# Hybrid gated-linear-attention and pooling layer with top-4 mixture of 32 experts

A Trainium2 kernel in Tile, and a series of changes to it. Each change is traced through the code, then its result is given.

The kernel runs gated linear attention and a pooling branch over 1024 tokens, then routes each token to 4 of 32 experts. Each expert has 128 main slots, and some have one or two remainder blocks of 32 rows. Per expert, `gu_chunk` forms gate and up sums in PSUM, `act` applies the activation, `prep_a` transposes the result, and `dn_chunk` with `finish_e` multiplies by the down weights and scatters into `acc` (the last expert goes to `final_out` instead). The FP32 products of the main slots are taken as three matmuls on high and low parts, and in iteration `e` the down pass of expert `e - 1` follows the gate and up pass of expert `e`. Tile generates the semaphores and slot waits, `T.strict` pins the TensorE order in the expert loop, and a run-time loop handles overflow blocks.

## The inputs

The reference program's inputs, by name, type and shape:

~~~text
x: float32 [1, 1024, 1024]
c: float32 [1, 1024]
ctx: float32 [1, 256, 1024]
c_ctx: float32 [1024]
w_ada: float32 [1, 1024, 6144]
b_ada: float32 [1, 6144]
norm_mix_w: float32 [1, 1024]
norm_mlp_w: float32 [1, 1024]
w_in: float32 [1, 1024, 2080]
w_gk_f: float32 [1, 16, 256]
b_gk_f: float32 [1, 256]
w_gk_b: float32 [1, 16, 256]
b_gk_b: float32 [1, 256]
gla_norm_w: float32 [1, 128]
w_pool: float32 [1, 4, 128, 128]
pool_scale: float32 [1, 512]
w_out: float32 [1, 1024, 1024]
w_router: float32 [1, 1024, 32]
b_router: float32 [1, 32]
w_gu: float32 [1, 32, 1024, 2048]
b_gu: float32 [1, 32, 2048]
w_down: float32 [1, 32, 1024, 1024]
b_down: float32 [1, 32, 1024]
final_norm_w: float32 [1024]
~~~

## The kernel

This version passes the check below. Parts that the changes do not touch are left out, as marked.

~~~python
from contextlib import ExitStack
import numpy as np
import concourse.bass as bass
import concourse.tile as tile
from concourse import mybir
from concourse._compat import with_exitstack
F32 = mybir.dt.float32
F32R = mybir.dt.float32r
BF16 = mybir.dt.bfloat16
I32 = mybir.dt.int32
U32 = mybir.dt.uint32
AF = mybir.ActivationFunctionType
ALU = mybir.AluOpType
PSUM = bass.MemoryType.PSUM
ET = mybir.EngineType
P = 128
D = 1024
KT = D // P
NTOK = 1024
NCTX = 256
NT = NTOK // P
GW = 64
NE = 32
TOPK = 4
EPS = 1e-6
CAP0 = 128
CAPR = 32
NREM = 16
CAP = CAP0 + 2 * CAPR
PAD = CAP
NROW = NTOK + PAD
MAXBLK = 32
WINDOWS = (2, 4, 8, 16)
# ... lines 34 to 37 left out
        def cnt(n):
            p = np.arange(n)
            return np.clip(p + hi + 1, 0, n) - np.clip(p - lo, 0, n)
# ... lines 41 to 44 left out
def tile_hybrid_layer(ctx: ExitStack, tc: tile.TileContext, x, c, ctx_in, c_ctx, w_ada, b_ada, norm_mix_w,
# ... lines 46 to 54 left out
    V, S, G = nc.vector, nc.scalar, nc.gpsimd
    def dump(name, ap):
        if name in dbg:
            nc.sync.dma_start(dbg[name], ap)
    class InOrder:
        strict = False
        def matmul(self, *a, **k):
            i = nc.tensor.matmul(*a, **k)
            if self.strict:
                tc.keep_in_program_order(i)
        def transpose(self, *a, **k):
            i = nc.tensor.transpose(*a, **k)
            if self.strict:
                tc.keep_in_program_order(i)
    T = InOrder()
    def ld(dst, src):
        tc.keep_in_program_order(nc.sync.dma_start(dst, src))
    def pool(name, **kw):
        return tc.tile_pool(name=name, bufs=kw.pop("bufs", 1), reuse_waits="tile", **kw)
# ... lines 74 to 81 left out
    RS = [ringp.tile([P, 2048], F32, name=f"ring{i}") for i in range(3)]
    mix = mp.tile([P, 8192], F32, name="mix")
    MS = [mix[:, 2048 * i:2048 * i + 2048] for i in range(4)]
    poolT = mix[:, 0:4096].rearrange("p (g t) -> p g t", g=4)
    def o_tile(t):
        return mix[:, 4096 + 512 * t:4608 + 512 * t]
    ti = MS[3][:, 1024:1152].bitcast(I32)
    G.iota(ti, pattern=[[1, P]], base=0, channel_multiplier=-1)
    tms = cp.tile([P, P], F32, name="tms")
    V.tensor_copy(tms, ti)
    ident = cp.tile([P, P], F32, name="ident")
    V.tensor_scalar(ident, tms, 0.0, None, op0=ALU.is_equal)
    ones = cp.tile([P, P], F32, name="ones")
    V.memset(ones, 1.0)
    nhalf = cp.tile([P, 8], F32, name="nhalf")
    V.memset(nhalf, -0.5)
    ax = cp.tile([P, 2, KT], F32, name="ax")
    shx = cp.tile([P, 2, KT], F32, name="shx")
    def rstd_of(dst, ss, n):
        w = ss.shape[-1]
        V.tensor_scalar(ss, ss, 1.0 / n, EPS, op0=ALU.mult, op1=ALU.add)
        G.tensor_tensor(dst, ss, nhalf[:, :w], op=ALU.pow)
    pinned = [False]
    def split(hl, src, eng=V):
        S.activation(hl[:, 0], src, AF.Copy)
        i = eng.tensor_tensor(hl[:, 1], src, hl[:, 0].bitcast(F32), op=ALU.subtract)
        if pinned[0]:
            tc.keep_in_program_order(i)
    def mm3(o, lh, ll, rh, rl, start, stop):
        T.matmul(o, lh, rh, start=start, stop=False)
        T.matmul(o, lh, rl, start=False, stop=False)
        T.matmul(o, ll, rh, start=False, stop=stop)
    mixer = ExitStack()
    hp = mixer.enter_context(pool("hp"))
    hi = hp.tile([P, KT, 512], F32R, name="hi")
    lo = hp.tile([P, KT, 512], F32R, name="lo")
    hlp = mixer.enter_context(pool("hlp", bufs=3))
    gp = mixer.enter_context(pool("gp"))
    qT = gp.tile([P, 2, NTOK], F32, name="qT", tag="qT")
    kT = gp.tile([P, 2, NTOK], F32, name="kT")
    vr = gp.tile([P, NT, 512], F32, name="vr")
    wsg = gp.tile([P, NT, 512], F32, name="wsg")
    r2 = gp.tile([P, 640], F32, name="r2")
    wnc = gp.tile([P, 1], F32, name="wnc")
    wrp = gp.tile([P, 2, KT, 32], F32R, name="wrp", tag="wrp")
# ... lines 127 to 129 left out
    def rows_of(buf, i):
        return buf[:, 2 * i:2 * i + 2].rearrange("p a n -> p (a n)")
    def x_rows(t):
        h, j = divmod(t, 4)
        if h == 0:
            return rows_of(vr if j < 2 else wsg, j % 2)
        return rows_of(wsg if j < 2 else vr, 2 + j % 2)
# ... lines 137 to 140 left out
    def bank(tag):
        return ps.tile([P, 512], F32, name="p" + tag, tag=tag, bufs=4 if tag == "a" else 2)
# ... lines 143 to 149 left out
    def add_ada0(q, i):
        src = wad[:, 4 * i:4 * i + 4, 0:2048].rearrange("p k (s n) -> p k s n", s=2)
        items.append(dict(kind="a0", load=[(lambda s, g=g: s.rearrange("p (s k n) -> p s k n", k=4, s=2)[:, g],
                                            src[:, :, g, q * 256:q * 256 + 256]) for g in range(2)]))
    def add_ada(g, k):
        items.append(dict(kind="ada", load=[(lambda s: s, wad[:, k, g * 2048:g * 2048 + 2048])]))
    def add_w(w, k0, c0, n):
        per = 1024 // n
        for u in range(2):
# ... lines 159 to 162 left out
    C_Q, C_K, C_V, C_G, C_R, C_P = 0, 256, 512, 1024, 1536, 1568
    ada_seq = [(g, k) for g in (1, 2) for k in range(KT)]
    aseq = iter(ada_seq)
    def add_adas(n):
        for g, k in [next(aseq) for _ in range(n)]:
            add_ada(g, k)
# ... lines 169 to 191 left out
    PU = (6, 7)
    RTILES = RS + [MS[2]]
    HL = {}
# ... lines 195 to 210 left out
    def done(i):
        items[i]["done"] = True
        pump()
    def split_to(n):
        while st_["split"] < min(n, len(units)):
# ... lines 216 to 218 left out
            if st_["split"] == len(units) - 1:
                hl = gp.tile([P, 2, 1024], F32R, name="hl3", tag="qT")
            else:
                hl = hlp.tile([P, 2, 1024], F32R, name="hl", tag="hl")
# ... lines 223 to 277 left out
    def later(n, fn):
        todo.append((tick[0] + n, fn))
    def ticked():
        tick[0] += 1
        for it in [t for t in todo if t[0] <= tick[0]]:
            todo.remove(it)
            it[1]()
    def flush(n=999):
        end = tick[0] + n
        while any(t[0] <= end for t in todo):
            ticked()
    cc = ip.tile([P, 2, KT], F32, name="cc")
# ... lines 290 to 302 left out
    cs_ = ip.tile([P, 2, KT], F32, name="cs_")
# ... lines 304 to 309 left out
    c24 = ip.tile([P, 24], F32, name="c24")
# ... lines 311 to 314 left out
    HA = dbg.get('HA', 0)
    rsx = ip.tile([P, 4], F32, name="rsx")
    def norm_rows(xt, keep=None, known=False):
        rs = tp.tile([P, 1], F32, name="rs", tag="rs", bufs=4) if keep is None else rsx[:, keep:keep + 1]
        if not known:
            junk = tp.tile([P, 512], F32, name="junk", tag="full")
            ss = tp.tile([P, 1], F32, name="ss", tag="ss", bufs=4)
# ... lines 322 to 324 left out
    def hidden_k(rows, which, k):
# ... lines 326 to 329 left out
        full = tp.tile([P, 512], F32, name="full", tag="full")
# ... lines 331 to 337 left out
    def ada0(q):
# ... lines 339 to 348 left out
        rows = tp.tile([P, 512], F32, name="rows", tag="full")
# ... lines 350 to 355 left out
        def bc(off):
            return c24[:, off + 2 * q:off + 2 * q + 2, None].to_broadcast([P, 2, 2])
# ... lines 358 to 364 left out
    def ada_chunk(n):
# ... lines 366 to 374 left out
        if k == KT - 1:
# ... lines 376 to 378 left out
            rows = tp.tile([P, 512], F32, name="rows", tag="full")
            S.activation(rows, pg, AF.Copy)
            nc.gpsimd.dma_start(modd[4 * (g - 1):4 * g], rows[0:P:32])
    def proj_r(n, outs):
        pr = bank("a")
        for k in range(KT):
            mm3(pr[:32, :n], wrh[:, k], wrl[:, k], hi[:, k, :n], lo[:, k, :n], k == 0, k == KT - 1)
        for b, src, dst in outs:
            V.tensor_copy(r2[b:b + 32, dst], pr[:32, src])
    q16 = 1.0 / 16.0
    cum = kp.tile([P, 2, 136], F32, name="cum")
    msk = kp.tile([P, 2, P], U32, name="msk")
    wgk = kp.tile([P, 512], F32, name="wgk")
    at = [kp.tile([P, 2, 2, P], F32, name=f"at{d}") for d in range(2)]
    st8 = [kp.tile([P, 2, P], F32, name=f"S{d}") for d in range(2)]
# ... lines 394 to 423 left out
    L = [dict() for _ in steps]
    seen = set()
    def operands(j):
        d, t, lat = steps[j]
        if lat:
            return d, t, lat, kT, vr, r2[64 * (t // 4):64 * (t // 4) + 33, (t % 4) * P:(t % 4 + 1) * P], \
                64 * (t // 4), slice(t * P, (t + 1) * P)
        return d, t, lat, kcT, vcr, r2[64 * t:64 * t + 33, 512:640], 64 * t, slice(t * P, (t + 1) * P)
    def s_gate(j):
# ... lines 433 to 436 left out
        gl = wk.tile([P, 256], F32, name="gl", tag="gl")
# ... lines 438 to 442 left out
    def s_cum(j):
# ... lines 444 to 449 left out
        kt = wk.tile([P, 2, P], F32, name="kt", tag="kt")
        es = wk.tile([P, 2, 6], F32, name="es", tag="es", bufs=4)
        S.activation(kt, bm[:, :, :P], AF.Exp, scale=-1.0)
        if lat:
            qt = wk.tile([P, 2, P], F32, name="qt", tag="qt", bufs=3)
# ... lines 455 to 461 left out
    def s_rows(j):
# ... lines 463 to 467 left out
        kr = wk.tile([P, 256], F32, name="kr", tag="kr")
# ... lines 469 to 483 left out
    def s_state(j):
# ... lines 485 to 497 left out
        def f_us(b):
            us = wk.tile([P, 2, P], F32, name="us", tag="us")
            for p in range(2):
                S.activation(us[:, p], pU[b][:, p * P:(p + 1) * P], AF.Copy, scale=es[:, p, 4 + b:5 + b])
            uss[b] = us
        def f_sp(b):
            if lat:
                sps[b] = wk.tile([P, 2, P], F32, name="sp", tag=f"sp{b}", bufs=1)
                for p in range(2):
                    S.activation(sps[b][:, p], Sd[:, p], AF.Copy, scale=es[:, p, b:b + 1])
        def f_s(b):
            for p in range(2):
                V.scalar_tensor_tensor(Sd[:, p], Sd[:, p], es[:, p, 2 + b:3 + b], uss[b][:, p],
                                       op0=ALU.mult, op1=ALU.add)
# ... lines 512 to 547 left out
    def finish0(t):
        sq = wk.tile([P, 4], F32, name="sq", tag="sq")
        junk = wk.tile([P, P], BF16, name="junk2", tag="junk2", bufs=1)
# ... lines 551 to 553 left out
        rs = wk.tile([P, 4], F32, name="rs4", tag="rs4", bufs=6)
# ... lines 555 to 566 left out
        def at_(j, f):
            if 0 <= j < n:
                f(j)
# ... lines 570 to 587 left out
    RH = NTOK // GW
    def pool_points(pb):
        ca = pb.tile([P, RH, 80], F32, name="ca")
        ra = pb.tile([P, 31, GW], F32, name="ra")
# ... lines 592 to 631 left out
    V.tensor_tensor(wrl, wr, wrh.bitcast(F32), op=ALU.subtract)
    def hidden(rows, which):
        kdone = [0]
        def upto(n):
            while kdone[0] < min(KT, n):
                hidden_k(rows, which, kdone[0])
                kdone[0] += 1
        return upto
    def ev_q(tok):
        def ev(j, p):
            if j < 2:
                S.activation(qT[:, j, tok], p, AF.Copy, scale=0.125)
            else:
                V.tensor_copy(kT[:, j - 2, tok], p)
        return ev
    def ev_v(t0):
        return lambda j, p: S.activation(vr[:, t0 + j], p, AF.Copy)
    def ev_g(t0):
        def ev(j, p):
            sgm = tp.tile([P, 512], F32, name="sgm", tag="full")
            S.activation(sgm, p, AF.Exp, scale=-1.0)
            S.activation(sgm, sgm, AF.Ln, bias=1.0)
            S.activation(sgm, sgm, AF.Exp, scale=-1.0)
            V.tensor_tensor(wsg[:, t0 + j], sgm, p, op=ALU.mult)
        return ev
    def ev_p(tok):
        return lambda j, p: V.tensor_copy(poolT[:, j, tok], p)
    tokA, tokB = slice(0, 512), slice(512, 1024)
    na = [0]
    def some_ada():
        n = na[0]
        if n < len(ada_seq) and all(it.get("done") for it in items[:ada_items[n]]) and "tile" in items[ada_items[n]]:
            na[0] += 1
            ada_chunk(n)
# ... lines 666 to 687 left out
    OT = ((0, 1, 6, 7), (2, 3, 4, 5))
    SEQ = OT[1] + OT[0]
# ... lines 690 to 739 left out
    wpl = gp.tile([P, 4, P], F32, name="wpl", tag="wrp")
    ld(wpl, w_pool[0].rearrange("g c d -> c g d"))
    psb = tp.tile([P, 512], F32, name="psb", tag="full")
# ... lines 743 to 760 left out
    def pre_g(kd):
        hidA(kd + 4)
        if kd >= 4:
            for _ in ppt:
                pass
            mix_to(1, kd - 2)
# ... lines 767 to 777 left out
    lg = rp.tile([P, NT, NE], F32, name="lg")
    bt = MS[1][:, 0:768].bitcast(BF16).rearrange("p (i n) -> p i n", i=3)
    bdg = MS[1][0:96, D:2 * D]
    io = rp.tile([P, CAP], F32, name="io")
    tabT = rp.tile([P, 2, P], F32, name="tabT")
# ... lines 783 to 785 left out
    pcols = rp.tile([P, 2], F32, name="pcol")
    pcol = pcols[:, 0:1]
    tcol = rp.tile([P, 2, NT], F32, name="tcol")
    for i, w in enumerate((P, 4 * P)):
        for j, t in enumerate(SEQ):
            G.memset(tcol[:, i, j:j + 1], float(w * t))
    pci = rp.tile([P, 1], I32, name="pci")
# ... lines 793 to 795 left out
    jcol = rp.tile([P, 1], F32, name="jcol")
    for j in range(4):
        V.memset(jcol[32 * j:32 * j + 32], float(j))
    emod = rp.tile([P, 1], F32, name="emod")
    V.scalar_tensor_tensor(emod, jcol, -32.0, pcol, op0=ALU.mult, op1=ALU.add)
    rsel = rp.tile([P, 2, 8], F32, name="rsel")
    rhot = rp.tile([P, 8], BF16, name="rhot")
    V.scalar_tensor_tensor(rsel[:, 0], io[:, 0:8], -4.0, emod.to_broadcast([P, 8]), op0=ALU.mult, op1=ALU.add)
    V.tensor_scalar(rsel[:, 1], rsel[:, 0], 0.0, None, op0=ALU.is_ge)
    V.scalar_tensor_tensor(rhot, rsel[:, 0], 4.0, rsel[:, 1], op0=ALU.is_lt, op1=ALU.mult)
    jeq = rp.tile([P, 4], F32, name="jeq")
    V.tensor_scalar(jeq, io[:, 0:4], jcol, None, op0=ALU.is_equal)
    rquart = rp.tile([P, 4, 8], BF16, name="rquart")
    V.tensor_tensor(rquart, rhot[:, None, :].to_broadcast([P, 4, 8]), jeq[:, :, None].to_broadcast([P, 4, 8]), op=ALU.mult)
    ltm = rp.tile([P, NE], F32, name="ltm")
    V.tensor_scalar(ltm, io[:, 0:NE], emod, None, op0=ALU.is_lt)
    scol = rp.tile([P, 3], F32, name="scol")
    dcol = rp.tile([P, 3], F32, name="dcol")
    V.tensor_scalar(scol[:, 0:1], pcol, 4096.0, None, op0=ALU.add)
    V.tensor_scalar(dcol[:, 0:1], pcol, float(NTOK), None, op0=ALU.add)
    for g in range(2):
        V.tensor_scalar(scol[:, 1 + g:2 + g], emod, 4096.0 + CAP0 + CAPR * g, None, op0=ALU.add)
        V.tensor_scalar(dcol[:, 1 + g:2 + g], emod, float(NTOK + CAP0 + CAPR * g), 4.0, op0=ALU.add, op1=ALU.mult)
    lt = rp.tile([P, P], BF16, name="lt")
    V.tensor_scalar(lt, tms, 0.0, None, op0=ALU.is_gt)
    V.scalar_tensor_tensor(lt, ident, -4096.0, lt, op0=ALU.mult, op1=ALU.add)
    onb = rp.tile([P, P], BF16, name="onb")
    V.memset(onb, 1.0)
    mb = rp.tile([P, NT, NE], BF16, name="mb")
    pre = rp.tile([P, NT + 1, NE], BF16, name="pre")
    V.memset(pre[:, 0], 4096.0 / P)
    linc = rp.tile([NE, NE], F32, name="linc")
    V.tensor_scalar(linc, tms[:NE, :NE], 0.0, None, op0=ALU.is_ge)
    capc = rp.tile([NE, 1], F32, name="capc")
    capt = rp.tile([NE, 1], F32, name="capt")
    V.tensor_scalar(capc, pcol[:NE], float(NREM), float(CAPR), op0=ALU.is_lt, op1=ALU.mult)
    V.tensor_scalar(capt, pcol[:NE], 1.0, float(CAPR), op0=ALU.is_lt, op1=ALU.mult)
    V.tensor_tensor(capc, capc, capt, op=ALU.add)
    V.tensor_scalar(capc, capc, float(CAP0), None, op0=ALU.add)
    cap4 = rp.tile([NE, 1], F32, name="cap4")
# ... lines 836 to 846 left out
    g1b = bp.tile([P, D], F32, name="g1b")
    ld(g1b, modd[0:2, :].rearrange("a n -> (a n)")[None, :].broadcast_to([P, D]))
    wrt = bp.tile([P, KT, NE], F32, name="wrt")
    ld(wrt, w_router[0].rearrange("(k p) e -> p k e", p=P))
    brt = bp.tile([P, NE], F32, name="brt")
    ld(brt, b_router[0:1, :].broadcast_to([P, NE]))
    m24 = bp.tile([24, P], F32, name="m24")
# ... lines 854 to 856 left out
    cbr = bp.tile([P, NE], F32, name="cbr")
    def router_consts():
        pc = bank("t")
        T.transpose(pc[:, :24], m24, ident[:24, :24])
        m = bp.tile([P, 24], F32, name="m24T")
        V.tensor_copy(m, pc[:, :24])
        a2 = bp.tile([P, KT], F32, name="a2")
# ... lines 864 to 869 left out
    def lg_(t):
        return lg[:, SEQ.index(t)]
    def h_rows(t):
        half = int(t in OT[1])
        i = OT[half].index(t)
        pair = ((0, 3), (1, 2))[half][i % 2]
        return rows_of((vr, wsg)[i // 2], pair)
    ssq = bp.tile([P, NT, 2], F32, name="ssq")
    rsq = bp.tile([P, NT], F32, name="rsq")
    OUT = {}
    def ev_out(half, cb):
        last = half == 0 and cb == 1
        def then(f, *a):
            if last:
                f(*a)
            else:
                later(1, lambda: f(*a))
        cs = slice(512 * cb, 512 * cb + 512)
        def ev(j, p):
            t = OT[half][j]
            hx = h_rows(t)
            tm = bp.tile([P, 512], F32, name="tm", tag="tm")
# ... lines 892 to 897 left out
        def part1(t, j):
# ... lines 899 to 902 left out
            hT = bp.tile([P, 512], F32, name="hT", tag="hT", bufs=2)
            S.activation(hT, pp, AF.Copy)
            OUT[t, cb] = hT
            if cb == 1:
                s1 = bp.tile([P, 1], F32, name="s1", tag="s1", bufs=2)
# ... lines 908 to 925 left out
    def route(t):
        i = SEQ.index(t)
        m8 = h2b["pool"].tile([P, 8], F32, name="m8", tag="m8", bufs=4)
        i8 = h2b["pool"].tile([P, 8], U32, name="i8", tag="i8", bufs=2)
        V.max(m8, lg[:, i])
        V.max_index(i8, m8, lg[:, i])
        ixf = h2b["pool"].tile([P, TOPK], F32, name="ixf", tag="ixf", bufs=2)
        V.tensor_copy(ixf, i8[:, 0:TOPK])
        eq = h2b["pool"].tile([P, TOPK, NE], F32, name="eq", tag="eq", bufs=4)
# ... lines 935 to 940 left out
    def weights(i, m8, eq):
        ex = h2b["pool"].tile([P, TOPK], F32, name="ex", tag="ex", bufs=2)
        V.tensor_scalar(ex, m8[:, 0:TOPK], m8[:, 0:1], None, op0=ALU.subtract)
        sm = h2b["pool"].tile([P, 1], F32, name="sm", tag="sm", bufs=2)
# ... lines 945 to 949 left out
    def positions(h):
        pt = bank("t")
        m, q = (v[:, 4 * h:4 * h + 4].rearrange("p t e -> p (t e)") for v in (mb, pre))
        T.matmul(pt[:, :P], m, lt, start=True, stop=False)
        T.matmul(pt[:, :P], q, onb, start=False, stop=True)
        V.tensor_copy(tabT[:, h], pt[:, :P])
    def load_x(t):
        nc.gpsimd.dma_start(h_rows(t), xr[t * P:(t + 1) * P, :])
    def put_h2(t, by_pool=False):
        u = h2b["pool"].tile([P, D], F32, name="h2", tag="h2", bufs=2)
# ... lines 960 to 980 left out
    def pre_mix(half):
        return lambda kd: mix_to(half, kd + 4)
    def pre_next(kd):
        if kd >= 4:
            mix_to(0, kd - 2)
# ... lines 986 to 995 left out
    h2b = dict(pool=hp2, a2=hp2.tile([P, D], F32, name="a2b"), sh=hp2.tile([P, D], F32, name="sh2b"))
    nwb = hp2.tile([P, D], F32, name="nwb", tag="h2", bufs=2)
# ... lines 998 to 1001 left out
    weave(block("R", 512, 512, ev_out(1, 1), pre_next, 4))
    for i, t in enumerate(OT[1]):
        later(2 + 3 * i, lambda t=t: put_h2(t))
    later(3, build_bt)
# ... lines 1006 to 1017 left out
    g2b = rp.tile([P, D], F32, name="g2b")
    nc.scalar.dma_start(g2b, modd[6:8, :].rearrange("a n -> (a n)")[None, :].broadcast_to([P, D]))
    posm = rp.tile([P, NT, NE], F32, name="posm")
    lgn = rp.tile([P, NT, NE], F32, name="lgn")
    info = rp.tile([P, NT, NE, 7], BF16, name="info")
    g2r = rp.tile([P, 256], F32, name="g2r")
    dfl = rp.tile([P, 3, NE], F32, name="dfl")
    nblk1 = rp.tile([1, 2], I32, name="nblk1")
    erow = rp.tile([1, NE], I32, name="erow")
    ixl = rp.tile([P, 1], I32, name="ixl")
# ... lines 1028 to 1034 left out
    with tc.high_priority():
        pcp = pdn.tile([P, 2, 512], F32, name="pcp", tag="d")
# ... lines 1037 to 1040 left out
        crow = tp.tile([P, NE + 1], F32, name="crow")
        V.tensor_copy(crow, pc[:, 0:NE + 1])
        cnt = crow[:, NE:NE + 1]
        rk = tp.tile([P, 2, NE], F32, name="rk")
        V.tensor_scalar(rk[:, 0], crow[:, 0:NE], cnt, None, op0=ALU.is_gt)
        V.scalar_tensor_tensor(rk[:, 1], crow[:, 0:NE], cnt, ltm, op0=ALU.is_equal, op1=ALU.mult)
        rank = tp.tile([P, 1], F32, name="rank")
        V.tensor_reduce(rank, rk.rearrange("p a e -> p (a e)"), axis=mybir.AxisListType.X, op=ALU.add)
        eqr = tp.tile([P, NE], F32, name="eqr")
        V.tensor_scalar(eqr, io[:, 0:NE], rank, None, op0=ALU.is_equal)
        pbd = tp.tile([P, 4, NE], F32, name="pbd")
# ... lines 1052 to 1056 left out
        py = prm.tile([P, 2, P], F32, name="py", tag="r")
# ... lines 1058 to 1068 left out
    def route_weights():
# ... lines 1070 to 1072 left out
        px = ptr.tile([P, 2, P], F32, name="px", tag="t")
        for h in range(2):
            T.transpose(px[:, h], flat[:, h * P:(h + 1) * P], ident)
        wT = tp.tile([P, 2, P], F32, name="wT")
        S.activation(wT, px, AF.Copy)
        py = ptr.tile([P, 2, P], F32, name="pyw", tag="t")
# ... lines 1079 to 1081 left out
        eq = tp.tile([P, NT, NE], F32, name="eq")
# ... lines 1083 to 1089 left out
    def route_blocks():
        erb = tp.tile([NE, 2 * NE + 1], F32, name="erb")
        V.tensor_copy(erb[:, 0:NE], pe_[:NE, 0:NE])
        nb = tp.tile([NE, 1], F32, name="nb")
        tmp1 = tp.tile([NE, 1], F32, name="tmp1")
        over = tp.tile([NE, 1], F32, name="over")
        pcs = ptr.tile([NE, 8], F32, name="pcs", tag="t")
# ... lines 1097 to 1103 left out
        pb = ptr.tile([P, 3, NE], F32, name="pblk", tag="t")
        nbb = tp.tile([NE, 2, MAXBLK], F32, name="nbb")
# ... lines 1106 to 1110 left out
        inc = tp.tile([MAXBLK, 3, NE], F32, name="inc")
# ... lines 1112 to 1114 left out
        le = tp.tile([MAXBLK, NE], F32, name="le")
        V.tensor_scalar(le, inc[:, 0], pcol[:MAXBLK], None, op0=ALU.is_le)
        rb_ = tp.tile([MAXBLK, 1], F32, name="rb_")
        V.tensor_reduce(rb_, le, axis=mybir.AxisListType.X, op=ALU.add)
        V.tensor_tensor(le, le, inc[:, 1], op=ALU.mult)
        first = tp.tile([MAXBLK, 1], F32, name="first")
        V.tensor_reduce(first, le, axis=mybir.AxisListType.X, op=ALU.add)
        row = tp.tile([MAXBLK, 136], F32, name="row")
        V.memset(row, 0.0)
        V.tensor_scalar(row[:, 0:NE], io[:MAXBLK, 0:NE], rb_, None, op0=ALU.is_equal)
        capb = tp.tile([MAXBLK, 1], F32, name="capb")
        V.tensor_tensor(le, row[:, 0:NE], inc[:, 2], op=ALU.mult)
        V.tensor_reduce(capb, le, axis=mybir.AxisListType.X, op=ALU.add)
        eb = tp.tile([MAXBLK, 1], F32, name="eb")
# ... lines 1129 to 1134 left out
        ebi = tp.tile([MAXBLK, 1], I32, name="ebi")
# ... lines 1136 to 1139 left out
    RX = [rxp.tile([P, 2048], F32, name=f"ringx{i}") for i in range(2)]
# ... lines 1141 to 1146 left out
    bq = ap.tile([P, 4, 512], BF16, name="bq", tag="bq")
    def bias_rows():
        perm = ap.tile([P, 2 * D], BF16, name="perm", tag="y")[:, 0:1536].rearrange(
# ... lines 1150 to 1153 left out
        for q in range(4):
            pb = ptr.tile([P, 512], F32, name="pbq", tag="t")
# ... lines 1156 to 1159 left out
    def wslot():
        nslot[0] += 1
        return slots[nslot[0] % 8]
# ... lines 1163 to 1168 left out
    R = {}
    def prep_sel(i, parts=None):
        r = order[i]
        sel = xp.tile([P, NT, CAP], BF16, name="sel", tag="sel")
        for cs in parts or [slice(0, CAP0 + CAPR * nrem[i])]:
            w = cs.stop - cs.start
            s_ = V.tensor_tensor(sel[:, :, cs], io[:, None, cs].to_broadcast([P, NT, w]),
                                 posm[:, :, r:r + 1].to_broadcast([P, NT, w]), op=ALU.is_equal)
            if parts:
                tc.keep_in_program_order(s_)
        R["sel", i] = sel
    def route_main(i, pq, main):
        r, sel = order[i], R["sel", i]
        for t in range(NT):
            T.matmul(pq[:, 0, main], sel[:, t, 0:P], info[:, t, r, main], start=(t == 0), stop=(t == NT - 1))
    def route_rem(i, pq, rem):
        r, sel = order[i], R["sel", i]
        for g in range(nrem[i]):
            for t in range(NT):
                for j in range(4):
                    T.matmul(pq[32 * j:32 * j + 32, 1 + g, rem], sel[:, t, P + CAPR * g:P + CAPR * (g + 1)],
                             info[:, t, r, rem], start=(t == 0), stop=(t == NT - 1))
    def gather_main(i, pq):
        r = order[i]
        ix = xp.tile([P, 1], I32, name="ix", tag="ix", bufs=4)
# ... lines 1194 to 1196 left out
        xg = xp.tile([P, D], F32, name="xg2", tag="xg2", bufs=1)
# ... lines 1198 to 1200 left out
    def gather_rem(i, pq):
        r = order[i]
        R["ixr", i], R["xq", i] = [], []
        for g in range(nrem[i]):
            ir = xp.tile([P, 1], I32, name="ixr", tag="ixr", bufs=5)
            V.scalar_tensor_tensor(ir, pq[:, 1 + g, 5:6], pq[:, 1 + g, 6:7], dfl[:, 1 + g, r:r + 1],
                                   op0=ALU.add, op1=ALU.add)
            xr_ = xp.tile([P, 256], F32, name="xq", tag="xq", bufs=3)
# ... lines 1209 to 1212 left out
    def slot_weights(i, pq):
        n = 1 + nrem[i]
        wc = xp.tile([P, 3], F32, name="wc", tag="wc", bufs=4)
        V.tensor_reduce(wc[:, :n], pq[:, :n, 2:5], axis=mybir.AxisListType.X, op=ALU.add)
        R["wc", i] = wc
    def prep_route(i):
        pq = ptr.tile([P, 3, 8], F32, name="pq", tag="t")
        route_main(i, pq, slice(0, 5))
        route_rem(i, pq, slice(2, 7))
        gather_main(i, pq)
        gather_rem(i, pq)
        slot_weights(i, pq)
    def transpose_split(src, q, dst):
        pp = ptr.tile([P, 4, P], F32, name="pps", tag="t")
# ... lines 1227 to 1232 left out
    def transpose_rem(src, dst):
        pp = ptr.tile([P, 2, P], F32, name="ppr", tag="t")
        for i in range(2):
            T.transpose(pp[:, i], src[:, i * P:(i + 1) * P], ident)
        S.activation(dst, pp, AF.Copy)
    def prep_x(e, part):
        if part == 0:
            R["xT", e] = xp.tile([P, 2, KT, P], F32R, name="xT", tag="xT")
        if part < 2:
            transpose_split(R["xg", e], part, R["xT", e])
        else:
            R["xqT", e] = []
            for src in R["xq", e]:
                dst = xp.tile([P, 2, P], F32, name="xqT", tag="xqT", bufs=3)
                transpose_rem(src, dst)
                R["xqT", e].append(dst)
    def prep_a(e, part):
        if part == 0:
            R["aT", e] = (xp.tile([P, 2, KT, P], F32R, name="aTl", tag="xT") if e == NE - 1 else
                          ap.tile([P, 2, KT, P], F32R, name="aT", tag="aT"))
        if part < 2:
            transpose_split(R["act", e], part, R["aT", e])
        else:
            R["aqT", e] = []
            for src in R["actq", e]:
                dst = ap.tile([P, 2, P], F32, name="aqT", tag="aqT", bufs=2)
                transpose_rem(src, dst)
                R["aqT", e].append(dst)
# ... lines 1261 to 1266 left out
    RAW, HL, EV = {}, {}, {}
    AHEAD_LOAD, AHEAD_SPLIT = 5, 2
# ... lines 1269 to 1283 left out
    def split_to(n):
        while pos_split[0] < min(n, len(stream)):
            key = stream[pos_split[0]]
            hl = hlp.tile([P, 2, 2048], F32R, name="hl", tag="hl")
            if pos_split[0] == 0:
                for u in range(2):
                    cs = slice(1024 * u, 1024 * u + 1024)
                    split(hl[:, :, cs], RAW[key][:, cs])
            else:
                split(hl, RAW[key])
            HL[key] = hl
            pos_split[0] += 1
    GU, DN = {}, {}
    def gu_start(e):
        g = pgu.tile([P, 4, 512], F32, name="pG", tag="g")
        rs = []
        if nrem[e]:
            rs.append(prm.tile([P, 512], F32, name="pR", tag="r"))
        if nrem[e] > 1:
            rs.append(pdn.tile([P, 2, 512], F32, name="pR1", tag="d")[:, 0])
        GU[e] = (g, rs)
    def gu_bias(e):
        g, rs = GU[e]
        q, j = divmod(order[e], 8)
        for n in range(4):
            rows = slice(32 * n, 32 * n + 32)
            T.matmul(g[:, n], rhot[rows, j:j + 1].to_broadcast([32, P]), bq[rows, q], start=False, stop=False)
    def gu_chunk(e, k):
        g, rs = GU[e]
        xT = R["xT", e]
        hl = HL.pop(("gu", e, k))
        for n in range(4):
            mm3(g[:, n], xT[:, 0, k], xT[:, 1, k], hl[:, 0, n * 512:n * 512 + 512],
                hl[:, 1, n * 512:n * 512 + 512], k == 0, k == KT - 1)
        if k == (3 if rs else 1):
            gu_bias(e)
        if k % 4 < 3:
            return
        raws = [(q, RAW.pop(("gu", e, q)).rearrange("p (h n) -> p h n", h=2)) for q in range(k - 3, k + 1)]
        for r, xq in zip(rs, R["xqT", e]):
            for q, raw in raws:
                for j in range(4):
                    T.matmul(r[32 * j:32 * j + 32], xq[:, q % 2, 32 * (q // 2):32 * (q // 2) + 32],
                             raw[:, :, 256 * j:256 * j + 256], start=(q == 0), stop=(q == KT - 1))
                if q:
                    continue
                s_, jj = divmod(order[e], 8)
                for h in range(2):
                    for j in range(4):
                        T.matmul(r[32 * j:32 * j + 32, 256 * h:256 * h + 256],
                                 rquart[:, 2 * h + j // 2, jj:jj + 1].to_broadcast([P, CAPR]),
                                 bq[:, s_, 256 * (j % 2):256 * (j % 2) + 256], start=False, stop=False)
    def act_unit(gate, up, w, tag, bufs):
        g = ap.tile([P, w], F32, name="ag", tag="ag" + tag)
        t = ap.tile([P, w], F32, name="at", tag="at" + tag, bufs=bufs)
        V.tensor_scalar(g, gate, 7.0, None, op0=ALU.min)
        S.activation(g, g, AF.Gelu_apprx_sigmoid)
        V.tensor_scalar(t, up, 1.0, -6.0, op0=ALU.add, op1=ALU.max)
        V.scalar_tensor_tensor(t, t, 8.0, g, op0=ALU.min, op1=ALU.mult)
        return t
    def act(e):
        g, rs = GU.pop(e)
        R["actq", e] = [act_unit(r[:, 0:256], r[:, 256:512], 256, "r", 2) for r in rs]
        R["act", e] = act_unit(g[:, 0:2].rearrange("p a n -> p (a n)"), g[:, 2:4].rearrange("p a n -> p (a n)"),
                               D, "m", 1)
    def dn_start(e):
        d = (pgu.tile([P, 4, 512], F32, name="pDl", tag="g")[:, 2:4] if e == NE - 1 else
             pdn.tile([P, 2, 512], F32, name="pD", tag="d"))
        rs = []
        if nrem[e]:
            r = prm.tile([P, 512], F32, name="pR2", tag="r")
            rs = [r[:, 256 * g:256 * g + 256] for g in range(nrem[e])]
        DN[e] = (d, rs)
    def dn_chunk(e, k0):
        d, rs = DN[e]
        aT = R["aT", e]
        hl = HL.pop(("dn", e, k0)).rearrange("p h (k n) -> p h k n", n=D)
        for u in range(2):
            k = k0 + u
            for n in range(2):
                mm3(d[:, n], aT[:, 0, k], aT[:, 1, k], hl[:, 0, u, n * 512:n * 512 + 512],
                    hl[:, 1, u, n * 512:n * 512 + 512], k == 0, k == KT - 1)
        if k0 < 6:
            return
        raws = [RAW.pop(("dn", e, q)).rearrange("p (k n) -> p k n", n=D) for q in (0, 2, 4, 6)]
        for g, (r, aq) in enumerate(zip(rs, R["aqT", e])):
            for k in range(KT):
                for j in range(4):
                    T.matmul(r[32 * j:32 * j + 32], aq[:, k % 2, 32 * (k // 2):32 * (k // 2) + 32],
                             raws[k // 2][:, k % 2, 256 * j:256 * j + 256],
                             start=(g == 0 and k == 0), stop=(k == KT - 1), skip_group_check=True)
    def finish_e(e):
        d, rs = DN.pop(e)
        wc, ix, ixr = R.pop(("wc", e)), R.pop(("ix", e)), R.pop(("ixr", e))
        y = slots[0][:, 0:D] if e == NE - 1 else ap.tile([P, D], F32, name="y", tag="y")
        if e == NE - 1:
            for n in range(2):
                cs = slice(512 * n, 512 * n + 512)
                V.scalar_tensor_tensor(y[:, cs], d[:, n], wc[:, 0:1], g2b[:, cs], op0=ALU.mult, op1=ALU.mult)
                split(F["y"][:, :, cs], y[:, cs])
        else:
            V.scalar_tensor_tensor(y, d.rearrange("p a n -> p (a n)"), wc[:, 0:1], g2b, op0=ALU.mult, op1=ALU.mult)
        if e == NE - 1:
            V.tensor_copy(ixl, ix)
            final_out()
            return
        nc.gpsimd.indirect_dma_start(out=acc, out_offset=bass.IndirectOffsetOnAxis(ap=ix[:, 0:1], axis=0),
                                     in_=y, in_offset=None, compute_op=ALU.add)
        for g, r in enumerate(rs):
            yq = ap.tile([P, 256], F32, name="yq", tag="yq", bufs=2)
            V.scalar_tensor_tensor(yq, r, wc[:, 1 + g:2 + g], g2r, op0=ALU.mult, op1=ALU.mult)
            nc.gpsimd.indirect_dma_start(out=acc4, out_offset=bass.IndirectOffsetOnAxis(ap=ixr[g][:, 0:1], axis=0),
                                         in_=yq, in_offset=None, compute_op=ALU.add)
    F = {}
    def final_rows():
        F["h"] = []
        for t in range(NT):
            h = slots[1 + t // 2][:, D * (t % 2):D * (t % 2) + D]
            nc.sync.dma_start(h, acc[t * P:(t + 1) * P, :])
            F["h"].append(h)
    def final_tables():
        F["y"] = ap.tile([P, 2, D], F32R, name="yhl", tag="aT")
        F["to"] = xp.tile([P, D], F32R, name="to", tag="xg2", bufs=1)
        row = ap.tile([P, D], F32, name="trow", tag="agm")
        G.iota(row.bitcast(I32), pattern=[[1, D]], base=0, channel_multiplier=0)
        ixf = xp.tile([P, 1], F32, name="ixf")
# ... lines 1410 to 1412 left out
        F["fw"] = ap.tile([P, D], F32, name="fw", tag="bq")
        nc.sync.dma_start(F["fw"], final_norm_w[None, :].broadcast_to([P, D]))
        st = F["st"] = xp.tile([P, 2, D], F32R, name="wb", tag="xT")
        S.activation(st[0:96, 1], bdg, AF.Copy)
        G.tensor_tensor(st[32:64, 1], bdg[32:64], st[32:64, 1].bitcast(F32), op=ALU.subtract)
        w3 = ap.tile([P, NT, 3, NE], F32, name="w3", tag="atm")
        S.activation(w3, lgn[:, :, None, :].to_broadcast([P, NT, 3, NE]), AF.Copy)
        F["w3"] = w3
    def final_weights(h):
        pw = ptr.tile([P, 4, P], F32, name="pw3", tag="t")
        for i in range(4):
            T.transpose(pw[0:96, i], F["w3"][:, 4 * h + i].rearrange("p a e -> p (a e)"), ident)
        dst = F["st"][:, 0, 512 * h:512 * h + 512].rearrange("p (a t) -> p a t", a=4)
        S.activation(dst[0:96], pw[0:96], AF.Copy)
        V.tensor_tensor(dst[64:96], pw[64:96], dst[64:96].bitcast(F32), op=ALU.subtract)
    def final_out():
        FP = dbg.get('FP', (0, 2))
# ... lines 1430 to 1432 left out
        rs = [xp.tile([P, 1], F32, name="fr", tag="fr", bufs=NT) for _ in range(NT)]
        F["pb"] = {}
        def biases(t):
            i = SEQ.index(t)
            pb = pfp.tile([P, 2, 512], F32, name="pF", tag="f", bufs=4)
            for n in range(2):
                T.matmul(pb[:, n], F["st"][0:96, 0, i * P:(i + 1) * P], F["st"][0:96, 1, 512 * n:512 * n + 512],
                         start=True, stop=False)
            F["pb"][t] = pb
        def share(t):
# ... lines 1443 to 1448 left out
            junk = ap.tile([P, D], F32, name="fj", tag="agm")
            ss = xp.tile([P, 1], F32, name="fs", tag="fs", bufs=NT)
# ... lines 1451 to 1472 left out
    def advance():
        nonlocal ci
        load_to(ci + AHEAD_LOAD)
        split_to(ci + AHEAD_SPLIT)
        ci += 1
    nexp = dbg.get("nexp", NE)
    tc.keep_in_program_order(S.preload_act_table_set("gelu_apprx_sigmoid_and_others"))
    with tc.high_priority():
        for i in range(2):
            if i == 0:
                prep_sel(0, (slice(0, P), slice(P, P + CAPR * nrem[0])))
            pq = ptr.tile([P, 3, 8], F32, name="pq", tag="t")
            route_main(i, pq, slice(0, 2))
            gather_main(i, pq)
            if i == 0:
                prep_sel(1, (slice(0, CAP0 + CAPR * nrem[1]),))
            pq = pdn.tile([P, 3, 8], F32, name="pqr", tag="d")
            route_rem(i, pq, slice(5, 7))
# ... lines 1491 to 1496 left out
        split_to(1)
        pinned[0] = False
        for p_ in range(3):
            prep_x(0, p_)
    bias_rows()
    route_weights()
    dump("posm", posm)
    dump("wfull", lg)
    for i in range(2):
        pq = ptr.tile([P, 3, 8], F32, name="pq", tag="t")
# ... lines 1507 to 1509 left out
    T.strict = True
    A_AT, X_AT = (0, 2, 3), (4, 6, 7)
    for e in range(nexp + 1):
        if e < nexp:
            gu_start(e)
            for k in range(KT):
                advance()
                gu_chunk(e, k)
                if e > 0 and k in A_AT:
                    prep_a(e - 1, A_AT.index(k))
                if e + 1 < NE and k in X_AT:
                    prep_x(e + 1, X_AT.index(k))
                if e + 2 < NE and k == 6:
                    prep_sel(e + 2)
                if e + 2 < NE and k == 7 and e == 0:
                    prep_route(e + 2)
        if e > 0:
            dn_start(e - 1)
            for k0 in range(0, KT, 2):
                advance()
                with tc.high_priority() if e == NE - 1 else ExitStack():
                    if k0 == 0 and e < nexp:
                        act(e)
                    if e == NE - 1 and k0 >= 4:
                        prep_a(e, k0 // 2 - 2)
                dn_chunk(e - 1, k0)
                if k0 == 2 and e + 2 < NE:
                    prep_route(e + 2)
                if e == NE:
                    (final_tables, lambda: final_weights(0), lambda: final_weights(1), int)[k0 // 2]()
            finish_e(e - 1)
            if e == NE - 1:
                prep_a(e, 2)
                final_rows()
        elif nexp:
            act(e)
            route_blocks()
    T.strict = False
    ms.close()
    with ExitStack() as st:
        op = st.enter_context(tc.tile_pool(name="ov", bufs=1, reuse_waits="tile"))
        ow = st.enter_context(tc.tile_pool(name="ow", bufs=4, reuse_waits="tile"))
        pgu = st.enter_context(tc.tile_pool(name="pgu2", bufs=1, space=PSUM, reuse_waits="tile"))
        pdn = st.enter_context(tc.tile_pool(name="pdn2", bufs=1, space=PSUM, reuse_waits="tile"))
        ptr = st.enter_context(tc.tile_pool(name="ptr2", bufs=1, space=PSUM, reuse_waits="tile"))
        again = nc.values_load(nblk1[0:1, 1:2], min_val=0, max_val=1)
        with tc.For_i(0, again, 1):
            nc.gpsimd.indirect_dma_start(out=acc, out_offset=bass.IndirectOffsetOnAxis(ap=ixl[:, 0:1], axis=0),
                                         in_=slots[0][:, 0:D], in_offset=None, compute_op=ALU.add)
            eall = op.tile([1, MAXBLK], I32, name="eall")
            nc.sync.dma_start(eall, ove.rearrange("b o -> o b"))
            nblk = nc.values_load(nblk1[0:1, 0:1], min_val=0, max_val=MAXBLK - 1)
            with tc.For_i(0, nblk, 1) as ib:
                ev = nc.values_load(eall[0:1, bass.ds(ib, 1)], engines=[ET.SP], min_val=0, max_val=NE - 1)
                orow = op.tile([P, 136], F32, name="orow")
                nc.sync.dma_start(orow, ovt[bass.ds(ib, 1), :].broadcast_to([P, 136]))
                brow = op.tile([1, 2048], F32, name="brow")
                nc.sync.dma_start(brow, b_gu[0][bass.ds(ev, 1), :])
                wg, wd = [], []
                for k in range(KT):
                    s = ow.tile([P, 2048], F32, name="owg", tag="ow")
                    nc.sync.dma_start(s, w_gu[bass.ds(ev, 1), k * P:(k + 1) * P, :].rearrange("e p n -> (e p) n"))
                    wg.append(s)
                ohb = orow[:, None, 0:NE].to_broadcast([P, NT, NE])
                tt = op.tile([P, NT, NE], F32, name="tt")
                V.tensor_tensor(tt, posm, ohb, op=ALU.mult)
                pe = op.tile([P, NT], F32, name="pe")
# ... lines 1577 to 1579 left out
                we = op.tile([P, NT], F32, name="we")
                V.tensor_reduce(we, tt, axis=mybir.AxisListType.X, op=ALU.add)
                oi = op.tile([P, NT, 8], F32, name="oi")
# ... lines 1583 to 1585 left out
                sel = op.tile([P, NT, P], F32, name="osel")
                V.tensor_tensor(sel, io[:, None, 0:P].to_broadcast([P, NT, P]),
                                pe[:, :, None].to_broadcast([P, NT, P]), op=ALU.is_equal)
                pq = ptr.tile([P, 8], F32, name="opq", tag="t")
                for t in range(NT):
                    T.matmul(pq[:, 0:4], sel[:, t], oi[:, t, 0:4], start=(t == 0), stop=(t == NT - 1))
                q = op.tile([P, 8], F32, name="oq")
# ... lines 1593 to 1597 left out
                ix = op.tile([P, 1], I32, name="oix")
                V.tensor_copy(ix, q[:, 1:2])
                xg = op.tile([P, D], F32, name="oxg")
                nc.gpsimd.indirect_dma_start(out=xg, out_offset=None, in_=h2d,
                                             in_offset=bass.IndirectOffsetOnAxis(ap=ix[:, 0:1], axis=0))
                def transp(src, name):
                    dst = op.tile([P, KT, P], F32, name=name)
                    for qq in range(2):
                        pp = ptr.tile([P, 4, P], F32, name="opp", tag="t")
                        for i in range(4):
                            k = 4 * qq + i
                            T.transpose(pp[:, i], src[:, k * P:(k + 1) * P], ident)
                        S.activation(dst[:, 4 * qq:4 * qq + 4], pp, AF.Copy)
                    return dst
                xT = transp(xg, "oxT")
                pg = pgu.tile([P, 4, 512], F32, name="opg")
                for n in range(4):
                    T.matmul(pg[:, n], ones[0:1, 0:P], brow[:, n * 512:n * 512 + 512], start=True, stop=False)
                for k in range(KT):
                    for n in range(4):
                        T.matmul(pg[:, n], xT[:, k], wg[k][:, n * 512:n * 512 + 512], start=False, stop=(k == KT - 1))
                for k in range(0, KT, 2):
                    s = ow.tile([P, 2, D], F32, name="owd", tag="ow")
                    nc.sync.dma_start(s, w_down[bass.ds(ev, 1), k * P:(k + 2) * P, :]
                                      .rearrange("e (k p) n -> p (e k) n", p=P))
                    wd += [s[:, 0], s[:, 1]]
                g = op.tile([P, D], F32, name="og_")
                t_ = op.tile([P, D], F32, name="ot_")
                s_ = op.tile([P, D], F32, name="os_")
                V.tensor_scalar(g, pg[:, 0:2].rearrange("p a n -> p (a n)"), 7.0, None, op0=ALU.min)
                S.activation(s_, g, AF.Gelu_apprx_sigmoid)
                V.tensor_scalar(t_, pg[:, 2:4].rearrange("p a n -> p (a n)"), 1.0, -6.0, op0=ALU.add, op1=ALU.max)
                V.scalar_tensor_tensor(t_, t_, 8.0, s_, op0=ALU.min, op1=ALU.mult)
                aT = transp(t_, "oaT")
                pd = pdn.tile([P, 2, 512], F32, name="opd")
# ... lines 1633 to 1635 left out
                y = op.tile([P, D], F32, name="oy")
                V.scalar_tensor_tensor(y, pd.rearrange("p a n -> p (a n)"), q[:, 0:1], g2b, op0=ALU.mult, op1=ALU.mult)
                nc.gpsimd.indirect_dma_start(out=acc, out_offset=bass.IndirectOffsetOnAxis(ap=ix[:, 0:1], axis=0),
                                             in_=y, in_offset=None, compute_op=ALU.add)
            fw = op.tile([P, D], F32, name="ofw")
            nc.sync.dma_start(fw, final_norm_w[None, :].broadcast_to([P, D]))
            for t in range(NT):
                rs_ = slice(t * P, (t + 1) * P)
                h = op.tile([P, D], F32, name="oh", tag="oh", bufs=2)
                nc.sync.dma_start(h, acc[rs_, :])
                pw = ptr.tile([P, P], F32, name="opw", tag="t")
                T.transpose(pw[:NE], lgn[:, SEQ.index(t)], ident)
                wt = op.tile([NE, P], F32, name="owt", tag="owt")
                S.activation(wt, pw[:NE], AF.Copy)
                pd = pdn.tile([P, 2, 512], F32, name="opd")
# ... lines 1651 to 1653 left out
                junk = op.tile([P, D], F32, name="oj", tag="oj")
                ss = op.tile([P, 1], F32, name="os", tag="os", bufs=2)
                S.activation(junk, h, AF.Square, accum_out=ss)
                rs = op.tile([P, 1], F32, name="or", tag="or", bufs=2)
# ... lines 1658 to 1660 left out
_INS = ['x', 'c', 'ctx', 'c_ctx', 'w_ada', 'b_ada', 'norm_mix_w', 'norm_mlp_w', 'w_in', 'w_gk_f', 'b_gk_f',
        'w_gk_b', 'b_gk_b', 'gla_norm_w', 'w_pool', 'pool_scale', 'w_out', 'w_router', 'b_router', 'w_gu',
        'b_gu', 'w_down', 'b_down', 'final_norm_w']
_OUTS = [((1, NTOK, D), 'float32')]
def kernel(**inputs):
# ... lines 1666 to 1672 left out
    for name, a in feeds:
        arrays[f"in_{name}_dram"] = a
        args.append(nc.dram_tensor(f"in_{name}_dram", a.shape, mybir.dt.from_np(a.dtype), kind="ExternalInput").ap())
    for i, (shape, dtype) in enumerate(_OUTS):
        dt = mybir.dt.from_np(np.dtype(dtype))
        args.append(nc.dram_tensor(f"out_{i}_dram", shape, dt, kind="ExternalOutput").ap())
# ... lines 1679 to 1683 left out
~~~

## The check

Each version is built for the chip and then run in the instruction-level simulator with its race detector on. The run must end, and the outputs must be finite and agree with the reference within bounds. A version can fail by a data race (a PSUM bank conflict among them), a semaphore race, a deadlock, NaN or inf, wrong values, a read of memory that it has not written, or a refusal by the build. The simulator fills memory that was never written with NaN and refuses most reads of bytes that still belong to an earlier tile. Tile gives a tile its slot at its first write; tiles of one tag take their slots in the order in which the code first writes them, while other ready work may be reordered; a deadlock over slots is found when the kernel is built.

## Change 1, to the kernel above

~~~diff
--- before.py
+++ after.py
@@ -1330,9 +1330,15 @@
                 s_, jj = divmod(order[e], 8)
                 for h in range(2):
                     for j in range(4):
+                        rows = slice(64 * h + 32 * (j // 2), 64 * h + 32 * (j // 2) + 32)
                         T.matmul(r[32 * j:32 * j + 32, 256 * h:256 * h + 256],
-                                 rquart[:, 2 * h + j // 2, jj:jj + 1].to_broadcast([P, CAPR]),
-                                 bq[:, s_, 256 * (j % 2):256 * (j % 2) + 256], start=False, stop=False)
+                                 rhot[rows, jj:jj + 1].to_broadcast([32, CAPR]),
+                                 bq[rows, s_, 256 * (j % 2):256 * (j % 2) + 256],
+                                 start=(h == 0), stop=False, skip_group_check=True)
+            for q, raw in raws:
+                for j in range(4):
+                    T.matmul(r[32 * j:32 * j + 32], xq[:, q % 2, 32 * (q // 2):32 * (q // 2) + 32],
+                             raw[:, :, 256 * j:256 * j + 256], start=False, stop=(q == KT - 1))
     def act_unit(gate, up, w, tag, bufs):
         g = ap.tile([P, w], F32, name="ag", tag="ag" + tag)
         t = ap.tile([P, w], F32, name="at", tag="at" + tag, bufs=bufs)
@@ -1415,7 +1421,7 @@
         st = F["st"] = xp.tile([P, 2, D], F32R, name="wb", tag="xT")
         S.activation(st[0:96, 1], bdg, AF.Copy)
         G.tensor_tensor(st[32:64, 1], bdg[32:64], st[32:64, 1].bitcast(F32), op=ALU.subtract)
-        w3 = ap.tile([P, NT, 3, NE], F32, name="w3", tag="atm")
+        w3 = ap.tile([P, NT, 3, NE], F32, name="w3", tag="y")
         S.activation(w3, lgn[:, :, None, :].to_broadcast([P, NT, 3, NE]), AF.Copy)
         F["w3"] = w3
     def final_weights(h):
@@ -1530,8 +1536,8 @@
                 with tc.high_priority() if e == NE - 1 else ExitStack():
                     if k0 == 0 and e < nexp:
                         act(e)
-                    if e == NE - 1 and k0 >= 4:
-                        prep_a(e, k0 // 2 - 2)
+                    if e == NE - 1 and k0 >= 2:
+                        prep_a(e, k0 // 2 - 1)
                 dn_chunk(e - 1, k0)
                 if k0 == 2 and e + 2 < NE:
                     prep_route(e + 2)
@@ -1539,7 +1545,6 @@
                     (final_tables, lambda: final_weights(0), lambda: final_weights(1), int)[k0 // 2]()
             finish_e(e - 1)
             if e == NE - 1:
-                prep_a(e, 2)
                 final_rows()
         elif nexp:
             act(e)
~~~

The change adds `rhot`-based bias matmuls with `start=(h == 0)` and a second loop over `raws` in `gu_chunk`, moves `w3` to tag `"y"`, and runs all of the last expert's `prep_a` inside the down loop. Two things are to be checked: whether `w3` takes its slot only after the last scatter from `y` has finished, and whether each product and the bias enter `r` exactly once.

`w3` takes 8 × 3 × 32 × 4 = 3072 bytes per partition, and `y` takes 4096. The last `y` of that tag is written in `finish_e(30)`, because expert 31 uses `slots[0]`. `final_tables` comes one iteration later, and a slot is released only after all accessors, the scatter included. This place holds.

`r` is `[P, 512]` F32, 2048 bytes, one bank. For `j = 0` the bias matmul with `h = 0` contracts rows 0–31 into `r[0:32, 0:256]`, and the one with `h = 1` contracts rows 64–95 into `r[0:32, 256:512]`. The matmuls between them write other quadrants. The Trainium skill's page "PSUM — Partial Sum Buffer" says that different row tiles may not write one bank and quadrant at the same time, and that software must separate them. `keep_in_program_order` fixes issue order and adds no wait, so these two 256-column writes race.

The second loop over `raws` also adds `q` 1 to 7 a second time. That shows only after the race.

Verdict: it fails with a data race.

Result: the version failed with a data race.

~~~text
PsumBankConflict: PSUM bank conflict (core 0): PE WRITE(pR_5078) and the earlier PE WRITE(pR_5078) both use PSUM bank 6, partitions 0-31, and nothing orders them: the earlier instruction is PE instruction #2778 and engine PE is only synchronized with PE instructions through #2728. PSUM collision: two Tensor Engine matmuls from different row tiles (stationary operands at SBUF partitions 0 and 64, tiling mode 32x32) write the same PSUM bank quadrant (partitions 0-31 and 0-31) without ordering. The PE array runs different row tiles of one tiling mode concurrently; on trn2 this is NRT error 1004 (PSUM_COLLISION) at 4 or more fp32 columns per matmul and silently wrong sums at 1-2 columns. Order the two with a semaphore wait, or put them on different banks. (neuron-cc's scheduler fences such pairs, in a pass concourse does not run; Tile serializes the accesses to each PSUM bank.)
[cut]
~~~

## Change 2, to the kernel above

This one passes the check and is taken as given; a later change starts from it.

~~~diff
--- before.py
+++ after.py
@@ -1507,22 +1507,21 @@
         route_main(i, pq, slice(2, 5))
         route_rem(i, pq, slice(2, 5))
         slot_weights(i, pq)
-    T.strict = True
-    A_AT, X_AT = (0, 2, 3), (4, 6, 7)
     for e in range(nexp + 1):
         if e < nexp:
             gu_start(e)
             for k in range(KT):
                 advance()
                 gu_chunk(e, k)
-                if e > 0 and k in A_AT:
-                    prep_a(e - 1, A_AT.index(k))
-                if e + 1 < NE and k in X_AT:
-                    prep_x(e + 1, X_AT.index(k))
+                if e > 0 and k < 3:
+                    prep_a(e - 1, k)
+                if e + 1 < NE and 3 <= k < 6:
+                    prep_x(e + 1, k - 3)
                 if e + 2 < NE and k == 6:
                     prep_sel(e + 2)
-                if e + 2 < NE and k == 7 and e == 0:
+                if e + 2 < NE and k == 7:
                     prep_route(e + 2)
+        T.strict = e == NE
         if e > 0:
             dn_start(e - 1)
             for k0 in range(0, KT, 2):
@@ -1530,11 +1529,9 @@
                 with tc.high_priority() if e == NE - 1 else ExitStack():
                     if k0 == 0 and e < nexp:
                         act(e)
-                    if e == NE - 1 and k0 >= 4:
-                        prep_a(e, k0 // 2 - 2)
+                    if e == NE - 1 and k0 >= 2:
+                        prep_a(e, k0 // 2 - 1)
                 dn_chunk(e - 1, k0)
-                if k0 == 2 and e + 2 < NE:
-                    prep_route(e + 2)
                 if e == NE:
                     (final_tables, lambda: final_weights(0), lambda: final_weights(1), int)[k0 // 2]()
             finish_e(e - 1)
~~~

## Change 3, to the kernel above

This one passes the check and is taken as given; a later change starts from it.

~~~diff
--- before.py
+++ after.py
@@ -1415,7 +1415,7 @@
         st = F["st"] = xp.tile([P, 2, D], F32R, name="wb", tag="xT")
         S.activation(st[0:96, 1], bdg, AF.Copy)
         G.tensor_tensor(st[32:64, 1], bdg[32:64], st[32:64, 1].bitcast(F32), op=ALU.subtract)
-        w3 = ap.tile([P, NT, 3, NE], F32, name="w3", tag="atm")
+        w3 = ap.tile([P, NT, 3, NE], F32, name="w3", tag="y")
         S.activation(w3, lgn[:, :, None, :].to_broadcast([P, NT, 3, NE]), AF.Copy)
         F["w3"] = w3
     def final_weights(h):
@@ -1530,8 +1530,8 @@
                 with tc.high_priority() if e == NE - 1 else ExitStack():
                     if k0 == 0 and e < nexp:
                         act(e)
-                    if e == NE - 1 and k0 >= 4:
-                        prep_a(e, k0 // 2 - 2)
+                    if e == NE - 1 and k0 >= 2:
+                        prep_a(e, k0 // 2 - 1)
                 dn_chunk(e - 1, k0)
                 if k0 == 2 and e + 2 < NE:
                     prep_route(e + 2)
@@ -1539,7 +1539,6 @@
                     (final_tables, lambda: final_weights(0), lambda: final_weights(1), int)[k0 // 2]()
             finish_e(e - 1)
             if e == NE - 1:
-                prep_a(e, 2)
                 final_rows()
         elif nexp:
             act(e)
~~~

## Change 4, to the kernel above

~~~diff
--- before.py
+++ after.py
@@ -1314,25 +1314,15 @@
         hl = HL.pop(("gu", e, k))
         for n in range(4):
             mm3(g[:, n], xT[:, 0, k], xT[:, 1, k], hl[:, 0, n * 512:n * 512 + 512],
-                hl[:, 1, n * 512:n * 512 + 512], k == 0, k == KT - 1)
-        if k == (3 if rs else 1):
-            gu_bias(e)
-        if k % 4 < 3:
+                hl[:, 1, n * 512:n * 512 + 512], False, k == KT - 1)
+        if k % 2 == 0:
             return
-        raws = [(q, RAW.pop(("gu", e, q)).rearrange("p (h n) -> p h n", h=2)) for q in range(k - 3, k + 1)]
+        raws = [RAW.pop(("gu", e, q)).rearrange("p (h n) -> p h n", h=2) for q in (k - 1, k)]
         for r, xq in zip(rs, R["xqT", e]):
-            for q, raw in raws:
+            for i, raw in enumerate(raws):
                 for j in range(4):
-                    T.matmul(r[32 * j:32 * j + 32], xq[:, q % 2, 32 * (q // 2):32 * (q // 2) + 32],
-                             raw[:, :, 256 * j:256 * j + 256], start=(q == 0), stop=(q == KT - 1))
-                if q:
-                    continue
-                s_, jj = divmod(order[e], 8)
-                for h in range(2):
-                    for j in range(4):
-                        T.matmul(r[32 * j:32 * j + 32, 256 * h:256 * h + 256],
-                                 rquart[:, 2 * h + j // 2, jj:jj + 1].to_broadcast([P, CAPR]),
-                                 bq[:, s_, 256 * (j % 2):256 * (j % 2) + 256], start=False, stop=False)
+                    T.matmul(r[32 * j:32 * j + 32], xq[:, i, 32 * (k // 2):32 * (k // 2) + 32],
+                             raw[:, :, 256 * j:256 * j + 256], start=False, stop=(k == KT - 1 and i == 1))
     def act_unit(gate, up, w, tag, bufs):
         g = ap.tile([P, w], F32, name="ag", tag="ag" + tag)
         t = ap.tile([P, w], F32, name="at", tag="at" + tag, bufs=bufs)
@@ -1343,9 +1333,9 @@
         return t
     def act(e):
         g, rs = GU.pop(e)
-        R["actq", e] = [act_unit(r[:, 0:256], r[:, 256:512], 256, "r", 2) for r in rs]
         R["act", e] = act_unit(g[:, 0:2].rearrange("p a n -> p (a n)"), g[:, 2:4].rearrange("p a n -> p (a n)"),
                                D, "m", 1)
+        R["actq", e] = [act_unit(r[:, 0:256], r[:, 256:512], 256, "r", 2) for r in rs]
     def dn_start(e):
         d = (pgu.tile([P, 4, 512], F32, name="pDl", tag="g")[:, 2:4] if e == NE - 1 else
              pdn.tile([P, 2, 512], F32, name="pD", tag="d"))
~~~

The change makes every `gu_chunk` matmul accumulate, drops the bias matmuls there, handles remainder products two chunks at a time, and swaps the two `act_unit` steps in `act`. Two things are to be checked: whether `xq[:, i, 32 * (k // 2):...]` pairs each `raw` with its own rows, and whether `g` and `r` are started and given their biases before the first accumulating product.

Remainder products are now issued at `k` = 1, 3, 5 and 7, with `raws` holding chunks `k - 1` and `k`. For `i = 0`, `q = k - 1` is even and `q // 2 = k // 2`; for `i = 1`, `q = k` is odd and `q // 2 = k // 2`. The slice equals `xq[:, q % 2, 32 * (q // 2):...]`, so the pairing holds.

`gu_start` only makes tiles. The diff replaces `k == 0` by `False` in `mm3` and deletes the call `gu_bias(e)`, so the first access to `pG` is `T.matmul(o, lh, rh, ...)` of `gu_chunk(0, 0)` with `start=False`. Without a start, a matmul adds wherever earlier matmuls left the written bit set. `pG`, `pD`, `pR` and tag `t` need 4 + 2 + 1 + 1 banks, all eight, so they lie over banks that `bank("t")` and others used. That matmul reads bytes `pG` never wrote and that still belong to such a tile. A chip could add the stale sums.

`pR` has the same fault at `k == 1`, and the biases are missing; both come later. The swapped `act_unit` calls use separate tiles and tags.

Verdict: it reads memory that it has not written, or goes out of bounds.

Result: the version read memory that it had not written, or went out of bounds.

~~~text
RuntimeError: Attempt to read data for psum tensor pG_5077 (id: 333) accessed memory that's potentially conflicting with
  - pt_4577 (line 142, id: 313)
~~~

## Change 5, on top of change 3

~~~diff
--- before.py
+++ after.py
@@ -805,8 +805,6 @@
     V.scalar_tensor_tensor(rhot, rsel[:, 0], 4.0, rsel[:, 1], op0=ALU.is_lt, op1=ALU.mult)
     jeq = rp.tile([P, 4], F32, name="jeq")
     V.tensor_scalar(jeq, io[:, 0:4], jcol, None, op0=ALU.is_equal)
-    rquart = rp.tile([P, 4, 8], BF16, name="rquart")
-    V.tensor_tensor(rquart, rhot[:, None, :].to_broadcast([P, 4, 8]), jeq[:, :, None].to_broadcast([P, 4, 8]), op=ALU.mult)
     ltm = rp.tile([P, NE], F32, name="ltm")
     V.tensor_scalar(ltm, io[:, 0:NE], emod, None, op0=ALU.is_lt)
     scol = rp.tile([P, 3], F32, name="scol")
@@ -1321,18 +1319,19 @@
             return
         raws = [(q, RAW.pop(("gu", e, q)).rearrange("p (h n) -> p h n", h=2)) for q in range(k - 3, k + 1)]
         for r, xq in zip(rs, R["xqT", e]):
+            if k == 3:
+                s_, jj = divmod(order[e], 8)
+                for h in range(2):
+                    for j in range(4):
+                        rows = slice(64 * h + 32 * (j // 2), 64 * h + 32 * (j // 2) + 32)
+                        T.matmul(r[32 * j:32 * j + 32, 256 * h:256 * h + 256],
+                                 rhot[rows, jj:jj + 1].to_broadcast([32, CAPR]),
+                                 bq[rows, s_, 256 * (j % 2):256 * (j % 2) + 256],
+                                 start=(h == 0), stop=False, skip_group_check=True)
             for q, raw in raws:
                 for j in range(4):
                     T.matmul(r[32 * j:32 * j + 32], xq[:, q % 2, 32 * (q // 2):32 * (q // 2) + 32],
-                             raw[:, :, 256 * j:256 * j + 256], start=(q == 0), stop=(q == KT - 1))
-                if q:
-                    continue
-                s_, jj = divmod(order[e], 8)
-                for h in range(2):
-                    for j in range(4):
-                        T.matmul(r[32 * j:32 * j + 32, 256 * h:256 * h + 256],
-                                 rquart[:, 2 * h + j // 2, jj:jj + 1].to_broadcast([P, CAPR]),
-                                 bq[:, s_, 256 * (j % 2):256 * (j % 2) + 256], start=False, stop=False)
+                             raw[:, :, 256 * j:256 * j + 256], start=False, stop=(q == KT - 1))
     def act_unit(gate, up, w, tag, bufs):
         g = ap.tile([P, w], F32, name="ag", tag="ag" + tag)
         t = ap.tile([P, w], F32, name="at", tag="at" + tag, bufs=bufs)
~~~

The change removes `rquart` and issues the remainder bias in `gu_chunk` ahead of the products, using 32-row slices of `rhot` and `bq` with `start=(h == 0)`. Two things are to be checked: whether the `rows` slices select the same bias rows as `rquart` did, and whether each quadrant of `r` is cleared once, so that both column halves keep their bias when the products accumulate.

`rows` starts at 64h + 32(j // 2) = 32(2h + j // 2). `rquart` was `rhot` times `jeq`, and `jeq` compares `io[:, 0:4]` with `jcol`, which holds `j` on partitions 32j to 32j + 31. Quarter `2 * h + j // 2` thus kept exactly those 32 rows, so the slices select the same bias.

In each quadrant `j`, `start=(h == 0)` clears the bits once, `h = 1` overwrites the other 256 columns, and every product accumulates. The sums are right on paper, but the contraction is now 32 rows high. For `j = 0`, `h = 0` uses rows 0–31 and writes `r[0:32, 0:256]`; `h = 1` uses rows 64–95 and writes `r[0:32, 256:512]`. `r` is 2048 bytes, one bank, so both hit the same bank and quadrant from row tiles 0 and 64.

The Trainium skill's page "PSUM — Partial Sum Buffer" says such writes raise a collision from four FP32 columns up; here there are 256. The three matmuls between them write other quadrants, and `keep_in_program_order` adds no wait. The two writes are unordered.

Verdict: it fails with a data race.

Result: the version failed with a data race.

~~~text
PsumBankConflict: PSUM bank conflict (core 0): PE WRITE(pR_5076) and the earlier PE WRITE(pR_5076) both use PSUM bank 6, partitions 0-31, and nothing orders them: the earlier instruction is PE instruction #2774 and engine PE is only synchronized with PE instructions through #2728. PSUM collision: two Tensor Engine matmuls from different row tiles (stationary operands at SBUF partitions 0 and 64, tiling mode 32x32) write the same PSUM bank quadrant (partitions 0-31 and 0-31) without ordering. The PE array runs different row tiles of one tiling mode concurrently; on trn2 this is NRT error 1004 (PSUM_COLLISION) at 4 or more fp32 columns per matmul and silently wrong sums at 1-2 columns. Order the two with a semaphore wait, or put them on different banks. (neuron-cc's scheduler fences such pairs, in a pass concourse does not run; Tile serializes the accesses to each PSUM bank.)
[cut]
~~~

## Change 6, on top of change 2

~~~diff
--- before.py
+++ after.py
@@ -1415,7 +1415,7 @@
         st = F["st"] = xp.tile([P, 2, D], F32R, name="wb", tag="xT")
         S.activation(st[0:96, 1], bdg, AF.Copy)
         G.tensor_tensor(st[32:64, 1], bdg[32:64], st[32:64, 1].bitcast(F32), op=ALU.subtract)
-        w3 = ap.tile([P, NT, 3, NE], F32, name="w3", tag="atm")
+        w3 = ap.tile([P, NT, 3, NE], F32, name="w3", tag="y")
         S.activation(w3, lgn[:, :, None, :].to_broadcast([P, NT, 3, NE]), AF.Copy)
         F["w3"] = w3
     def final_weights(h):
@@ -1532,11 +1532,12 @@
                     if e == NE - 1 and k0 >= 2:
                         prep_a(e, k0 // 2 - 1)
                 dn_chunk(e - 1, k0)
+                if k0 == 2 and e + 2 < NE:
+                    prep_route(e + 2)
                 if e == NE:
                     (final_tables, lambda: final_weights(0), lambda: final_weights(1), int)[k0 // 2]()
             finish_e(e - 1)
             if e == NE - 1:
-                prep_a(e, 2)
                 final_rows()
         elif nexp:
             act(e)
~~~

The change calls `prep_route(e + 2)` at `k0 == 2` in addition to the call at `k == 7`, drops the `prep_a(e, 2)` after `finish_e`, and gives `w3` the tag `"y"`. Two things are to be checked: whether the slots of `ix`, `ixr`, `wc`, `xq` and `xg2` suffice for every `prep_route` call, and whether the `"y"` slot is free when `w3` is first written.

For `e >= 1`, `prep_route(e + 2)` now runs at `k == 7` and at `k0 == 2`. `gather_rem` begins with `R["ixr", i], R["xq", i] = [], []`, and `R["wc", i]` is reassigned, so `finish_e` uses one set. At the second call `ix` holds experts `e - 1`, `e`, `e + 1` and the first call's tile: four of four. The first tile serves only its own gather, then returns to the free pool for the second. `wc` counts the same way, and its first tile has no reader. The old `xg2` and `xq` are read by `prep_x(e + 1, ...)` at `k` 3 to 5; the first call's copies and `ixr` are done with once their gathers land. No call needs more live slots than one call did.

`w3` needs 3072 bytes of a 4096-byte `"y"` slot. The last `y` is read by the scatter in `finish_e(30)`, one iteration before `final_tables`, and that scatter depends only on earlier code. Expert 31 uses `slots[0]`. `R["aqT", 31]` is still set, by `prep_a(e, 2)` at `k0 == 6`.

Verdict: it passes the check.

Result: the version passed the check.
